# A change to a kernel

A Trainium2 kernel in raw Bass. Each change is traced through the code before it is run; then its result is given, and at the end why.

## The inputs

From the reference program:

~~~python
D_MODEL = 1024
BATCH = 1
SEQ = 128
DEPTH = 2
DEC_BATCH = 1
DEC_SEQ = 256
PAST_LEN = 128
F32 = jnp.float32
GRID_W = 64
BLOCK = 128
ROPE_BASE = 10000.0
NEG = -1e30
LN_EPS = 1e-5
RMS_EPS = 1e-6
HY_W = 256
HY_BANDS = 16
HY_EMB = 1 + 2 * HY_BANDS
HY_FFN = 64
HY_SIN_FREQ = 1.0
HY_FAST_DECAY = 0.3
HY_SLOW_DECAY = 1.5
HY_TARGET = 1e-2
WIN_HEADS = 4
WIN_KV_HEADS = 2
WIN_HD = 64
WINDOW = 128
RET_HEADS = 4
RET_DK = 64
RET_DV = 128
MLA_HEADS = 4
MLA_Q_LORA = 256
MLA_KV_LORA = 128
MLA_NOPE = 64
MLA_ROPE = 32
MLA_V = 64
N_EXPERTS = 16
N_GROUPS = 4
TOP_K = 2
D_EXPERT = 256
ROUTE_SCALE = 2.5
N_BRANCH = 4
ALPHA = (2.0 * DEPTH) ** 0.25
BETA = (8.0 * DEPTH) ** -0.25
COL_SIZES = (3 * HY_W,
             WIN_HEADS * WIN_HD, WIN_KV_HEADS * WIN_HD, WIN_KV_HEADS * WIN_HD,
             RET_HEADS * RET_DK, RET_HEADS * RET_DK, RET_HEADS * RET_DV, RET_HEADS * RET_DV,
             MLA_Q_LORA, MLA_KV_LORA, MLA_ROPE,
             N_BRANCH * D_MODEL)
~~~

The reference program's inputs, by name, type and shape:

~~~text
x_prompt: float32 [1, 128, 1024]
x_sample: float32 [1, 256, 1024]
cache_win_k: float32 [1, 2, 128, 2, 64]
cache_win_v: float32 [1, 2, 128, 2, 64]
cache_mla_ckv: float32 [1, 2, 128, 128]
cache_mla_krope: float32 [1, 2, 128, 32]
state_ret_fwd: float32 [1, 2, 4, 64, 128]
state_ret_bwd: float32 [1, 2, 4, 64, 128]
c: float32 [1, 1024]
c_ctx: float32 [1024]
w_ada: float32 [2, 1024, 6144]
b_ada: float32 [2, 6144]
w_in: float32 [2, 1024, 7328]
hy_conv_w: float32 [2, 3, 768]
hy_conv_b: float32 [2, 768]
hy_w1: float32 [2, 33, 64]
hy_b1: float32 [2, 64]
hy_w2: float32 [2, 64, 64]
hy_b2: float32 [2, 64]
hy_w3: float32 [2, 64, 1024]
hy_bias: float32 [2, 2, 256]
win_sink: float32 [2, 4]
ret_decay_fwd: float32 [2, 4]
ret_decay_bwd: float32 [2, 4]
mla_q_norm: float32 [2, 256]
mla_kv_norm: float32 [2, 128]
mla_w_uq: float32 [2, 256, 384]
mla_w_ukv: float32 [2, 128, 512]
w_br_a: float32 [2, 256, 1024]
w_br_b: float32 [2, 256, 1024]
w_br_c: float32 [2, 512, 1024]
w_br_d: float32 [2, 256, 1024]
w_out: float32 [2, 1024, 1024]
ln1_g: float32 [2, 1024]
ln1_b: float32 [2, 1024]
ln2_g: float32 [2, 1024]
ln2_b: float32 [2, 1024]
router_w: float32 [1024, 16]
router_b: float32 [16]
moe_w_gate: float32 [2, 16, 1024, 256]
moe_w_up: float32 [2, 16, 1024, 256]
moe_w_down: float32 [2, 16, 256, 1024]
~~~

## The kernel

This version passes the check below. Parts that the changes do not touch are left out, as marked.

~~~python
import math
from contextlib import ExitStack
import numpy as np
import concourse.bass as bass
from concourse import mybir
F32 = mybir.dt.float32
F32R = mybir.dt.float32r
ALU = mybir.AluOpType
ACT = mybir.ActivationFunctionType
AX = mybir.AxisListType
P = 128
D = 1024
DT = D // P
DEPTH = 2
LP, LS = 128, 256
TOK = LP + LS
NT = TOK // P
# ... lines 18 to 27 left out
N_EXPERTS, N_GROUPS, D_EXPERT = 16, 4, 256
# ... lines 29 to 43 left out
ADA_UNITS = 2
ADA_BLOCKS = 6 * D // (ADA_UNITS * P)
ADA_FIRST = 2 * D // (ADA_UNITS * P)
EARLY_BLOCKS = 14
EARLY_UNITS = ADA_UNITS * EARLY_BLOCKS
EARLY_ROUND, EARLY_LOADS = 8, 8
EARLY_JOBS = (EARLY_UNITS - EARLY_ROUND) // 4
# ... lines 51 to 75 left out
def stages(layer):
# ... lines 77 to 139 left out
    s += [("g1", [], [f"g1{c}{h}" for c in range(2) for h in range(2)]),
          ("out", [f"out{k}" for k in range(DT)], [f"out{t}{h}" for t in range(NT) for h in range(2)]),
          ("h2T", [], [f"h2T{d}" for d in range(DT)])]
# ... lines 143 to 147 left out
    s += [] if layer else [(f"xr{i}", [], [f"xr{i}"]) for i in range(2, EARLY_JOBS)] + [
        ("xc1", [], ["xc1"])]
# ... lines 150 to 152 left out
IN_UNITS = ([f"hy{i}" for i in range(6)] + ["rk0", "rk1", "rq0", "rq1"] + [f"rv{i}" for i in range(4)]
# ... lines 154 to 157 left out
class Layer:
    def __init__(self, layer):
        self.stages = stages(layer)
        self.units = [u for _, us, _ in self.stages for u in us]
        self.jobs = [j for _, _, js in self.stages for j in js]
        self.unit_at = {u: i for i, u in enumerate(self.units)}
        self.units_before = [len(self.units[s::MIX_SLOTS]) if s < MIX_SLOTS else 0 for s in range(MOE_SLOTS)]
        self.job_at = {j: i for i, j in enumerate(self.jobs)}
        self.jobs_before = [len(self.jobs[b::BANKS]) for b in range(BANKS)]
        self.split_at = self.split_stages()
        for (at, _, _), (then, _, _), (later, _, _) in zip(self.stages, self.stages[1:], self.stages[2:]):
            if at.startswith("gate") and then[0] == "p":
                self.split_at[later] = self.split_at.pop(at) + self.split_at[later]
# ... lines 171 to 185 left out
        return at
LAYERS = [Layer(l) for l in range(DEPTH)]
assert SPLIT_UNITS == [u for u in LAYERS[1].units if u in IN_UNITS]
FILL_STAGE = {"rg0": 2, "pB0": 4, "rt": 4, "cn": 3}
FILL_TILE, FILL_EXPERT = 22, 16
CAP = [min(TOK, TOP_K * TOK // (r + 1)) for r in range(N_EXPERTS)]
DENSE = (0, 1)
SMALL = (11, 12, 13, 14, 15)
FULL = tuple(r for r in range(N_EXPERTS) if r not in DENSE + SMALL)
HALF = P // 2
assert all(CAP[r] <= HALF for r in SMALL)
ORDER = [0, 11, 10, 2, 12, 5, 3, 13, 9, 4, 14, 6, 8, 15, 7, 1]
FIRST, LAST = ORDER[0], ORDER[-1]
# ... lines 199 to 240 left out
    for before, r, after in zip(ORDER[1:], ORDER[2:-1], ORDER[3:]):
        s += [("gu", r, 0), ("tr", before)] + turned(after) + [("gu", r, 1), ("dn", before)]
    before = ORDER[-2]
# ... lines 244 to 279 left out
    for step in STEPS:
# ... lines 281 to 400 left out
def build(nc, x_in, cond, units_ada, units_in, units_br, units_out, units_moe, params, hy_w3, ln_rows, router_w,
# ... lines 402 to 404 left out
    with ExitStack() as ctx:
# ... lines 406 to 428 left out
        GR = sb("GR", [P, 6144])
# ... lines 430 to 453 left out
        split_at = [mixers_at]
# ... lines 455 to 526 left out
        lnr2 = region(R1, 8448, 2, D)
# ... lines 528 to 577 left out
        early_rows = [GR[:, 2048:3072], mixers[:, 11264:11776]] + [prm[:, 400 + 512 * i:912 + 512 * i] for i in range(EARLY_JOBS - 1)]
        early_loaded = [raw_sem(f"early_loaded{i}") for i in range(EARLY_LOADS)]
        early_used = raw_sem("early_used")
        early_rows_ready = raw_sem("early_rows_ready")
        early_mod_ready = raw_sem("early_mod_ready")
        b_early_ready = raw_sem("b_early_ready")
        now = [LAYERS[0]]
        slot_loaded = [raw_sem(f"slot_loaded{s}") for s in range(MOE_SLOTS)]
        layer_free = raw_sem("layer_free")
        filled = [raw_sem(f"bank_filled{b}") for b in range(BANKS)]
        drained = [raw_sem(f"bank_drained{b}") for b in range(BANKS)]
        per_layer = {}
        def sem(name, increments):
            s = raw_sem(name)
            per_layer[name] = increments
            return s
# ... lines 594 to 644 left out
        rows_ready = sem("rows_ready", 48)
        lnr_ready = sem("lnr_ready", 16)
        arg_ready = sem("arg_ready", 2)
# ... lines 648 to 654 stand in the diff
        taps_ready = sem("taps_ready", 6)
        K_ready = sem("K_ready", 6)
# ... lines 657 to 692 left out
        x2_ready = raw_sem("x2_ready")
        outs_stored = sem("outs_stored", 6 * 16)
        def settle(eng):
            eng.sem_inc(settled, 1)
        def bank(job):
            return now[0].job_at[job] % BANKS
        def filling(l, job):
            return l * JOBS_LAYER[bank(job)] + JOBS_LAYER[bank(job)] + now[0].job_at[job] // BANKS + 2
        def draining(l, job):
            return l * JOBS_LAYER[bank(job)] + now[0].job_at[job] // BANKS + 1
# ... lines 703 to 764 left out
        def _(sp):
# ... lines 766 to 842 left out
            sp.wait_ge(x2_ready, NT * (DEPTH - 1) + 1)
            sp.dma_start(y_prompt, X[:, 0, :]).then_inc(y_stored, 16)
            sp.wait_ge(x2_ready, NT * (DEPTH - 1) + 2)
            sp.dma_start(y_sample[:, 0, :], X[:, 1, :]).then_inc(y_stored, 16)
            sp.wait_ge(x2_ready, NT * (DEPTH - 1) + 3)
# ... lines 848 to 851 left out
        def _(pe):
            for b in range(BANKS):
                pe.sem_inc(drained[b], 1)
                pe.sem_inc(filled[b], JOBS_LAYER[b] + 1)
            pe.sem_inc(gu_used, per_layer["gu_used"])
            pe.sem_inc(layer_free, 1)
            pe.wait_ge(cst_ready, 32)
            pe.wait_ge(cond_ready, 1)
            for l in range(DEPTH):
# ... lines 861 to 871 left out
                def early_columns(job, n, source):
                    o = psum[:, bank(job), :]
                    for j in range(source.shape[1] // P):
                        i = mm(o[:, 2 * (n + j):2 * (n + j) + 2], source[:, j * P:(j + 1) * P], const("row_sel"),
                               start=True, stop=True)
                    return i
                def project(u, job):
# ... lines 879 to 881 left out
                    pe.wait_ge(drained[bank(job)], draining(l, job))
# ... lines 883 to 891 left out
                def project_rows(us, job):
                    for half, u in enumerate(us):
# ... lines 894 to 896 left out
                        for t in range(NT):
                            if half == 0:
                                pe.wait_ge(drained[bank(f"{job}{t}")], draining(l, f"{job}{t}"))
# ... lines 900 to 911 left out
                def turn_rows(job, parts):
                    pe.wait_ge(drained[bank(job)], draining(l, job))
# ... lines 914 to 922 left out
                def dft(order):
                    pe.wait_ge(vtok_ready, nth(l, vtok_ready, 3 * order + 3))
                    for f in range(FT):
                        pe.wait_ge(drained[bank(f"U{order}{f}")], draining(l, f"U{order}{f}"))
# ... lines 927 to 935 left out
                def idft(order, name):
                    pe.wait_ge(Yc_ready, nth(l, Yc_ready, order + 1))
                    pe.wait_ge(Ys_ready, nth(l, Ys_ready, order + 1))
                    for ct in range(2):
                        pe.wait_ge(drained[bank(f"{name}{ct}")], draining(l, f"{name}{ct}"))
# ... lines 941 to 948 left out
                def modulation(us, job):
                    pe.wait_ge(drained[bank(job)], draining(l, job))
# ... lines 951 to 963 left out
                def modulation_columns(n):
                    pe.wait_ge(mod_rows_ready, nth(l, mod_rows_ready, turn(l, n) + 1))
                    pe.wait_ge(drained[bank(f"m{n}")], draining(l, f"m{n}"))
# ... lines 967 to 971 left out
                def rows_of(job, col, ready):
                    wait_mod(pe, l, ready)
                    for c in range(2):
                        for h in range(2):
                            pe.wait_ge(drained[bank(f"{job}{c}{h}")], draining(l, f"{job}{c}{h}"))
# ... lines 977 to 981 left out
                def attend_scores(n, t):
                    for h in range(HEADS):
                        pe.wait_ge(drained[bank(f"s{n}{t}{h}")], draining(l, f"s{n}{t}{h}"))
# ... lines 985 to 1002 left out
                def attend_out(n, t):
                    pe.wait_ge(PT_ready, nth(l, PT_ready, (0 if n == "B" else 12) + 4 * t + 4))
                    pe.wait_ge(drained[bank(f"o{n}{t}")], draining(l, f"o{n}{t}"))
# ... lines 1006 to 1022 left out
                def fill(job, n, columns, free=True):
                    if free:
                        pe.wait_ge(drained[bank(job)], draining(l, job))
                    moving = condS[:].rearrange("p a b -> p (a b)")[:, 0:columns.stop - columns.start]
                    for _ in range(n):
                        mm(psum[:, bank(job), columns], ident, moving, start=True, stop=True, skip_group_check=True)
                for name, us, js in now[0].stages:
                    if name in FILL_STAGE and (l or name not in ("rt", "cn")):
                        fill(js[0], FILL_STAGE[name], slice(0, 256))
                    if name == "fil1":
                        pe.wait_ge(prm_ready, nth(l, prm_ready, 16))
                        pe.wait_ge(cst_rest_ready, 48)
                        pe.wait_ge(drained[bank("fil1")], draining(l, "fil1"))
# ... lines 1036 to 1043 left out
                    elif name == "fil2":
                        pe.wait_ge(sin_ready, nth(l, sin_ready, 1))
                        pe.wait_ge(drained[bank("fil2")], draining(l, "fil2"))
# ... lines 1047 to 1050 left out
                    elif name in ("hT", "h2T"):
                        xn = xn1 if name == "hT" else xn2
                        for t in range(NT):
                            pe.wait_ge(xn_ready, nth(l, xn_ready, (0 if name == "hT" else NT) + t + 1))
                            for d in range(DT):
                                if t == 0:
                                    pe.wait_ge(drained[bank(js[d])], draining(l, js[d]))
# ... lines 1058 to 1061 left out
                            if name == "h2T" and t == 0 and l == 0:
                                for n in range(EARLY_ROUND):
                                    early_modulation(n, psum[:, n, TOK:512]).then_inc(early_used, 1)
                                pe.wait_ge(early_rows_ready, 1)
                            elif t == 0 and l:
                                fill(js[0], FILL_TILE, slice(TOK, 512), free=False)
                    elif name == "xc0":
                        pe.wait_ge(drained[bank(name)], draining(l, name))
                        early_columns(name, 0, early_rows[0]).then_inc(filled[bank(name)], 1)
                    elif name[:2] == "xr":
                        pe.wait_ge(drained[bank(name)], draining(l, name))
                        for n in range(4):
                            i = early_modulation(EARLY_ROUND + 4 * int(name[2:]) + n,
                                                 psum[:, bank(name), n * P:(n + 1) * P])
                        i.then_inc(filled[bank(name)], 1)
                    elif name == "xc1":
                        pe.wait_ge(drained[bank(name)], draining(l, name))
                        for n in range(EARLY_JOBS):
                            pe.wait_ge(early_rows_ready, 2 + n)
                            i = early_columns(name, 4 * n, early_rows[1 + n])
                        i.then_inc(filled[bank(name)], 1)
                    elif name == "fil3":
                        pe.wait_ge(sin_ready, nth(l, sin_ready, 2))
                        pe.wait_ge(rows_ready, nth(l, rows_ready, 48))
                        for t in range(FT):
                            for o in range(2):
                                pe.wait_ge(drained[bank(f"fil3{t}{o}")], draining(l, f"fil3{t}{o}"))
                                mm(psum[:, bank(f"fil3{t}{o}"), :], fb[0:HY_FFN, t * P:(t + 1) * P],
                                        w3[0:HY_FFN, o * 512:(o + 1) * 512], start=True, stop=True).then_inc(filled[bank(f"fil3{t}{o}")], 1)
                    elif name == "K":
                        pe.wait_ge(taps_ready, nth(l, taps_ready, 6))
                        for f in range(FT):
                            for cs, taps in ((0, hs), (1, hd)):
                                job = "K" + "cs"[cs] + str(f)
                                pe.wait_ge(drained[bank(job)], draining(l, job))
# ... lines 1097 to 1104 left out
                    elif name == "hy":
                        for i6 in range(6):
                            project(f"hy{i6}", f"hy{i6}")
# ... lines 1108 to 1130 left out
                    elif name.startswith("ra"):
# ... lines 1132 to 1136 left out
                        pe.wait_ge(drained[bank(f"ra{h}a")], draining(l, f"ra{h}a"))
# ... lines 1138 to 1140 left out
                        pe.wait_ge(drained[bank(f"ra{h}b")], draining(l, f"ra{h}b"))
                        o = psum[:, bank(f"ra{h}b"), :]
                        mm(o[:, 0:LS], rk[p, j, LP + P:TOK], rq[p, j, LP:TOK], start=True, stop=True).then_inc(filled[bank(f"ra{h}b")], 1)
                    elif name.startswith("ro"):
# ... lines 1145 to 1153 left out
                        pe.wait_ge(drained[bank(f"ro{h}")], draining(l, f"ro{h}"))
# ... lines 1155 to 1165 left out
                    elif name == "rs":
                        pe.wait_ge(kd_ready, nth(l, kd_ready, 1))
                        for x in range(2):
                            pe.wait_ge(drained[bank("rs" + "fb"[x])], draining(l, "rs" + "fb"[x]))
# ... lines 1170 to 1174 left out
                    elif name == "qkrot":
                        pe.wait_ge(qB_raw, nth(l, qB_raw, 2))
                        pe.wait_ge(kB_raw, nth(l, kB_raw, 1))
                        pe.wait_ge(drained[bank("pq")], draining(l, "pq"))
# ... lines 1179 to 1182 left out
                        pe.wait_ge(drained[bank("pk")], draining(l, "pk"))
# ... lines 1184 to 1193 left out
                    elif name == "qD":
                        pe.wait_ge(dT_ready, nth(l, dT_ready, 3))
                        for h in range(HEADS):
                            pe.wait_ge(drained[bank(f"qD{h}")], draining(l, f"qD{h}"))
# ... lines 1198 to 1202 left out
                    elif name == "rK":
                        pe.wait_ge(krr_ready, nth(l, krr_ready, 1))
                        pe.wait_ge(drained[bank("rK")], draining(l, "rK"))
# ... lines 1206 to 1209 left out
                    elif name == "kD":
                        for h in range(HEADS):
                            pe.wait_ge(drained[bank(f"kD{h}")], draining(l, f"kD{h}"))
# ... lines 1213 to 1216 left out
                    elif name == "vD":
                        for x in range(2):
                            pe.wait_ge(drained[bank(f"vD{x}")], draining(l, f"vD{x}"))
# ... lines 1220 to 1225 left out
                    elif name == "rD":
                        pe.wait_ge(qD_ready, nth(l, qD_ready, 4))
                        for x in range(2):
                            pe.wait_ge(drained[bank(f"rD{x}")], draining(l, f"rD{x}"))
# ... lines 1230 to 1256 left out
                    elif name.startswith("br"):
# ... lines 1258 to 1269 left out
                        for b, n in enumerate((2, 2, 4, 2)):
                            pe.wait_ge(drained[bank(f"br{d}{b}")], draining(l, f"br{d}{b}"))
# ... lines 1272 to 1279 left out
                    elif name == "out":
                        pe.wait_ge(merged_ready, nth(l, merged_ready, 8))
                        for j in js:
                            pe.wait_ge(drained[bank(j)], draining(l, j))
# ... lines 1284 to 1308 left out
                    elif name == "rt":
                        pe.wait_ge(hT_even, nth(l, hT_even, 8))
                        pe.wait_ge(hT_odd, nth(l, hT_odd, 8))
                        pe.wait_ge(drained[bank("rt")], draining(l, "rt"))
                        o = psum[:, bank("rt"), :]
                        settle(pe)
                        for k in range(DT):
                            r = slice(GROUP * (k % GROUPS), GROUP * (k % GROUPS + 1))
# ... lines 1317 to 1319 left out
                    elif name == "rl":
                        pe.wait_ge(rt_rows_ready, nth(l, rt_rows_ready, 1))
                        pe.wait_ge(drained[bank("rl")], draining(l, "rl"))
# ... lines 1323 to 1331 left out
                    elif name == "cn":
# ... lines 1333 to 1335 left out
                        pe.wait_ge(drained[bank("cn")], draining(l, "cn"))
# ... lines 1337 to 1356 left out
                    return slot(s), None
# ... lines 1358 to 1364 stand in the diff
                        pe.wait_ge(xs_low_ready, nth(l, xs_low_ready, len(SMALL_ROWS)))
# ... lines 1366 to 1368 left out
                    for j in (2 * part, 2 * part + 1):
                        hi, lo = unit_ready((r, j))
                        for t, (at, _, _, _) in enumerate(TILES[r]):
                            b = bank(jobs[t])
                            if j == 0:
                                pe.wait_ge(drained[b], draining(l, jobs[t]))
                            for kk in range(2):
# ... lines 1376 to 1386 left out
                                w = slice(kk * 512, (kk + 1) * 512)
# ... lines 1388 to 1400 left out
                def down(r):
                    w = [unit_ready((r, 4 + f)) for f in range(2)]
                    for t in range(len(TILES[r])):
                        n = TILE_AT[(r, t)] % NT
                        if r in SMALL:
                            job = f"dn{r}.{t}0"
                            pe.wait_ge(hidT_f_ready, nth(l, hidT_f_ready, sum(q in SMALL for q in ORDER[:ORDER.index(r) + 1])))
                            pe.wait_ge(drained[bank(job)], draining(l, job))
# ... lines 1409 to 1416 left out
                        for h in range(2):
                            job = f"dn{r}.{t}{h}"
                            pe.wait_ge(drained[bank(job)], draining(l, job))
                            o, c = psum[:, bank(job), :], slice(h * 512, (h + 1) * 512)
                            for f in range(2):
# ... lines 1422 to 1424 left out
                                i = mm(o, hidT_lo[:, n, f, :], hi[:, c], start=False, stop=f == 1 and r != LAST,
                                       skip_group_check=True)
                            if r == LAST:
                                pe.wait_ge(acc_ready, nth(l, acc_ready, t + 1))
# ... lines 1429 to 1435 left out
                for step in STEPS:
                    if step[0] == "gu":
# ... lines 1438 to 1441 left out
                        down(step[1])
                    elif step[0] == "xt":
                        turn_tile(step[1])
                    elif step[0] == "g2":
                        rows_of("g2", 40, ADA_BLOCKS)
        @block.gpsimd
        def _(pool):
            def one_layer(l):
                def product_s(order):
# ... lines 1451 to 1454 left out
                    o = slice(order * HYC, (order + 1) * HYC)
# ... lines 1456 to 1459 left out
                now[0] = LAYERS[l]
                if l:
                    for t in range(NT):
                        pool.wait_ge(x2_ready, NT * (l - 1) + t + 1)
# ... lines 1464 to 1466 left out
                pool.sem_inc(x_free, 1)
# ... lines 1468 to 1480 left out
                for name, us, js in now[0].stages:
# ... lines 1482 to 1566 left out
                pool.dma_start(lnr2, ln_rows[l, :, 2:4, :]).then_inc(ln2_ready, 16)
# ... lines 1568 to 1581 left out
        def _(act):
# ... lines 1583 to 1589 left out
            def rsqrt(a, b, value):
                if value is not None:
                    act.wait_ge(var_ready, value)
                F(rstd[:, a:b], mv[:, a:b, 1], ACT.Ln)
                act.drain()
                return F(rstd[:, a:b], rstd[:, a:b], ACT.Exp, scale=-0.5)
            def next_var():
                var_turn[0] += 1
                return nth(l, var_ready, var_turn[0])
            def plain_norm(xn, t, value, own_sums=False):
                if own_sums:
                    act.wait_ge(var_ready, value)
# ... lines 1602 to 1609 left out
                rsqrt(NT + t, NT + t + 1, value)
# ... lines 1611 to 1615 left out
            def statistics(t):
                act.wait_ge(sum_ready, nth(l, sum_ready, t + 1))
                F(xn1[:, t, :], X[:, t, :], ACT.Copy, scale=-1.0 / D, accum_out=nmean[:, t, 0:1])
                act.drain()
                v = mv[:, t, 1:2]
                F(xn1[:, t, :], X[:, t, :], ACT.Square, bias=nmean[:, t, 0:1], accum_out=v)
                act.drain()
                F(v, v, ACT.Copy, scale=1.0 / D, bias=LN_EPS)
                act.drain()
                rsqrt(t, t + 1, None).then_inc(rstd_ready, 1)
            def norms_of_mixers():
                load_ln_exp()
                rsqrt(0, 1, next_var()).then_inc(rstd_ready, 1)
                plain_norm(xn2, 0, next_var(), own_sums=True)
                rsqrt(1, 2, next_var()).then_inc(rstd_ready, 1)
                rsqrt(2, 3, next_var()).then_inc(rstd_ready, 1)
                if l == 0:
                    act.wait_ge(early_used, EARLY_ROUND)
                    F(early_rows[0].rearrange("p (a b) -> p a b", a=EARLY_ROUND), psum[:, :, TOK:512], ACT.Copy)
                    act.drain().then_inc(early_rows_ready, 1)
                plain_norm(xn2, 1, next_var(), own_sums=True)
                plain_norm(xn2, 2, next_var())
            def norms_of_experts():
# ... lines 1639 to 1647 stand in the diff
                if d >= 4:
                    act.wait_ge(merged_ready, nth(l, merged_ready, d - 3))
# ... lines 1650 to 1659 left out
            def silu_gate(r):
                for t, job in enumerate(step_jobs(("gu", r, 0))):
# ... lines 1662 to 1666 left out
                        F(sg[:, 0:P], psum[:, bank(job), 0:P], ACT.Silu)
                    else:
# ... lines 1669 to 1676 stand in the diff
                    act.wait_ge(filled[bank(job)], filling(l, job))
                    if n >= NT:
# ... lines 1679 to 1686 left out
            def take_turned(x):
                jobs = step_jobs(("xt", x))
                if x[0] == "s":
                    at, n = rows_of_tile(x)
                    act.wait_ge(filled[bank(jobs[0])], filling(l, jobs[0]))
                    F(xs[:, 0:4, at:at + n], psum[:, bank(jobs[0]), :].rearrange("p (a b) -> p a b", a=4)[:, :, 0:n],
                      ACT.Copy).then_inc(drained[bank(jobs[0])], 1)
# ... lines 1694 to 1699 left out
                for half, job in enumerate(jobs):
# ... lines 1701 to 1704 left out
            def scale_back(t):
                act.wait_ge(weights_ready, nth(l, weights_ready, 1))
                act.wait_ge(rows_back[t], nth(l, rows_back[t], 32))
                F(back_rows[0][:, t, :], back_rows[0][:, t, :], ACT.Identity, scale=wab[:, 0, t:t + 1])
                act.drain().then_inc(scaled_ready, 1)
# ... lines 1710 to 1721 left out
            for l in range(DEPTH):
                var_turn[0] = NT
                now[0] = LAYERS[l]
# ... lines 1725 to 1731 left out
                def high_of_out(k):
                    act.wait_ge(slot_loaded[slot_of(f"out{k}")], loading(l, f"out{k}"))
# ... lines 1734 to 1740 stand in the diff
                        wait_read(act, l, SPLIT_UNITS[n - 2])
                    elif l:
                        wait_place_of_layer_before(act, l, MIX_SLOTS + n)
                    F(u_hi[:, n % 2, :], ring[:, slot_of(u), :, :].rearrange("p a b -> p (a b)"), ACT.Copy)
                    act.drain().then_inc(u_hi_ready, 1)
# ... lines 1746 to 1748 left out
                def take_early_rows(n):
                    job = f"xr{n}"
                    act.wait_ge(filled[bank(job)], filling(l, job))
                    F(early_rows[1 + n], psum[:, bank(job), :], ACT.Copy).then_inc(drained[bank(job)], 1)
# ... lines 1753 to 1759 stand in the diff
                        if n in (first, first + 1):
# ... lines 1761 to 1767 left out
                    elif name in ("hT", "h2T"):
                        wait_mod(act, l, ADA_FIRST if name == "hT" else ADA_BLOCKS)
                        s, sc = (0, 8) if name == "hT" else (24, 32)
                        for d in range(1, DT, 2):
                            act.wait_ge(filled[bank(js[d])], filling(l, js[d]))
                            o = psum[:, bank(js[d]), :]
                            h = h32 if name == "hT" else h2
# ... lines 1775 to 1779 left out
                            if name == "h2T":
                                continue
                            act.wait_ge(hT_even, nth(l, hT_even, (0 if name == "hT" else 4) + d // 2 + 1))
# ... lines 1783 to 1785 left out
                        if name == "h2T":
# ... lines 1787 to 1863 left out
                    elif name.startswith("ro"):
                        load_ln_exp()
                        rsqrt(0, NT, next_var()).then_inc(rstd_ready, 1)
# ... lines 1867 to 1882 left out
                    elif name[:2] in ("pB", "pD"):
# ... lines 1884 to 1888 left out
                        if name == "pB0":
# ... lines 1890 to 1899 left out
                            rsqrt(0, 2 * NT, None).then_inc(rstd_ready, 1)
# ... lines 1901 to 1963 left out
                for n, step in enumerate(STEPS):
                    for u in ROUNDED_AT[n]:
                        high_part(u)
                    if step[0] == "gu" and step[2] == 1:
# ... lines 1968 to 1971 left out
                        take_turned(step[1])
# ... lines 1973 to 1979 stand in the diff
                norms_of_experts()
        @block.vector
        def _(dve):
# ... lines 1983 to 1985 left out
            def variance(t, row):
                for h in range(2):
                    V.bn_stats(stats[:, t, h, :], X[:, t, h * 512:(h + 1) * 512])
                dve.drain()
                V.bn_aggr(mv[:, row, :], stats[:, t, :, :].rearrange("p a b -> p (a b)"))
                dve.drain()
                V.tensor_scalar(mv[:, row, 1:2], mv[:, row, 1:2], LN_EPS, None, ALU.add)
                if row >= NT:
                    V.tensor_scalar(nmean[:, t, 0:1], mv[:, row, 0:1], -1.0, None, ALU.mult)
                dve.drain().then_inc(var_ready, 1)
# ... lines 1996 to 2010 left out
            def product_c(order):
                dve.wait_ge(U_ready, nth(l, U_ready, 3 * order + 3))
                dve.wait_ge(K_ready, nth(l, K_ready, 6))
                o = slice(order * HYC, (order + 1) * HYC)
# ... lines 2015 to 2019 left out
            def scaled_sum(js, gbc, t):
                for h in range(2):
                    c = slice(h * 512, h * 512 + 512)
# ... lines 2023 to 2030 left out
            def norm_rows(t, rows, by_act=False):
                norm_turn[0] += 1
                dve.wait_ge(rstd_ready, nth(l, rstd_ready, norm_turn[0]))
                if by_act:
                    V.scalar_tensor_tensor(out=X[:, t, :], in0=X[:, t, :], scalar=nmean[:, t, 0:1], in1=rows[:, 0, :],
                                           op0=ALU.add, op1=ALU.mult)
                else:
                    V.scalar_tensor_tensor(out=X[:, t, :], in0=X[:, t, :], scalar=mv[:, t, 0:1], in1=rows[:, 0, :],
                                           op0=ALU.subtract, op1=ALU.mult)
                dve.drain()
                V.scalar_tensor_tensor(out=X[:, t, :], in0=X[:, t, :], scalar=rstd[:, t:t + 1],
                                       in1=rows[:, 1, :], op0=ALU.mult, op1=ALU.add)
                dve.drain()
            def add_back(t):
                dve.wait_ge(rows_back[t], nth(l, rows_back[t], 32))
                dve.wait_ge(scaled_ready, nth(l, scaled_ready, t + 1))
                V.scalar_tensor_tensor(out=back_rows[0][:, t, :], in0=back_rows[1][:, t, :], scalar=wab[:, 1, t:t + 1],
                                       in1=back_rows[0][:, t, :], op0=ALU.mult, op1=ALU.add)
                dve.drain().then_inc(acc_ready, 1)
# ... lines 2050 to 2060 left out
            def last_sum(t):
                for h in range(2):
                    job = f"dn{LAST}.{t}{h}"
# ... lines 2064 to 2069 left out
            def update_of_mixers(js):
                scaled_sum(js, g1bc, 0)
                variance(0, 0)
                norm_rows(0, lnr)
                dve.sem_inc(var_ready, 1)
                scaled_sum(js, g1bc, 1)
                variance(1, 1)
                scaled_sum(js, g1bc, 2)
                variance(2, 2)
                norm_rows(1, lnr)
                dve.sem_inc(var_ready, 1)
                norm_rows(2, lnr)
                variance(2, NT + 2)
# ... lines 2083 to 2105 stand in the diff
                V.tensor_tensor(rest(s), slot(s),
                                w_hi[:, m % HI_SLOTS, :].bitcast(F32), ALU.subtract)
                dve.drain().then_inc(w_lo_ready, 1)
            def hidden(r):
                for t, job in enumerate(step_jobs(("gu", r, 0))):
# ... lines 2111 to 2119 left out
                    elif r == LAST:
# ... lines 2121 to 2124 left out
                    else:
                        V.tensor_tensor(hid[n % 3][:, :].rearrange("p (a b) -> p a b", a=2),
                                        psum[:, bank(job), :].rearrange("p (a x b) -> p a x b", a=2, x=2)[:, :, 1, :],
# ... lines 2128 to 2135 stand in the diff
                    dve.wait_ge(hidT_hi_ready, nth(l, hidT_hi_ready, rounded_tiles(r, t)))
                    V.tensor_tensor(hidT_lo[:, n, :, :].rearrange("p a b -> p (a b)"), psum[:, bank(job), 0:2 * P],
# ... lines 2138 to 2140 left out
            def take_turned(x):
                jobs = step_jobs(("xt", x))
                if x[0] == "s":
                    at, n = rows_of_tile(x)
                    dve.wait_ge(filled[bank(jobs[1])], filling(l, jobs[1]))
                    V.tensor_copy(xs[:, 4:8, at:at + n], psum[:, bank(jobs[1]), :].rearrange(
                        "p (a b) -> p a b", a=4)[:, :, 0:n]).then_inc(drained[bank(jobs[1])], 1)
# ... lines 2148 to 2151 left out
                for half, job in enumerate(jobs):
                    dve.wait_ge(xg_hi_ready, nth(l, xg_hi_ready, 2 * i + half + 1))
                    k = slice(4 * half, 4 * half + 4)
# ... lines 2155 to 2158 left out
            def take_out(r):
                for t in range(len(TILES[r])):
# ... lines 2161 to 2165 left out
                    c = slice(0, 512) if r in SMALL else slice(512, 1024)
                    V.tensor_copy(out_rows[:, i % 2, c], psum[:, bank(job), :]).then_inc(drained[bank(job)], 1)
                    dve.drain().then_inc(out_dve, 1)
            for t in range(NT):
                variance(t, NT + t)
            for l in range(DEPTH):
                norm_turn[0] = 0
                now[0] = LAYERS[l]
                def early_columns(job, at, n):
                    dve.wait_ge(filled[bank(job)], filling(l, job))
                    V.tensor_tensor(modT[1][:, at:at + n, :], psum[:, bank(job), 0:2 * n].rearrange("p (a b) -> p a b", b=2),
                                    b_early[:, at:at + n].rearrange("p (a b) -> p a b", b=1).to_broadcast([P, n, 2]),
                                    ALU.add).then_inc(drained[bank(job)], 1)
                    dve.drain().then_inc(early_mod_ready, 1)
# ... lines 2180 to 2195 left out
                    dve.drain().then_inc(x_split, 1)
                def low_of_h2(d):
# ... lines 2198 to 2204 stand in the diff
                                    u_hi[:, n % 2, :].bitcast(F32), ALU.subtract)
                    dve.drain().then_inc(u_lo_ready, 1)
# ... lines 2207 to 2213 stand in the diff
                        m = modT[l][:, at:at + ADA_UNITS, :]
# ... lines 2215 to 2224 left out
                    elif name in ("hT", "h2T"):
                        s, sc = (0, 8) if name == "hT" else (24, 32)
                        for d in range(0, DT, 2):
                            dve.wait_ge(filled[bank(js[d])], filling(l, js[d]))
                            o = psum[:, bank(js[d]), :]
                            h = h32 if name == "hT" else h2
# ... lines 2231 to 2235 left out
                            if name == "hT" and d >= 2:
                                low_of_input(d - 2)
                                low_of_input(d - 1)
                        if name == "hT":
# ... lines 2240 to 2250 left out
                    elif name == "fil3":
                        dve.wait_ge(rows_ready, nth(l, rows_ready, 48))
                        for j in js:
# ... lines 2254 to 2257 left out
                            c = slice(o * HYC, (o + 1) * HYC)
# ... lines 2259 to 2261 left out
                    elif name == "hy":
                        dve.wait_ge(prm_ready, nth(l, prm_ready, 16))
                        dve.wait_ge(cst_rest_ready, 48)
# ... lines 2265 to 2271 stand in the diff
                            V.tensor_scalar(z, o[:, 0:TOK], cw[:, n, 1:2], part("conv_b")[:, n:n + 1], ALU.mult, ALU.add)
# ... lines 2273 to 2282 left out
                    elif name in ("vT", "uT"):
                        for t in range(NT):
                            dve.wait_ge(filled[bank(f"{name}{t}")], filling(l, f"{name}{t}"))
                            V.tensor_copy(vtok[:, t, :], psum[:, bank(f"{name}{t}"), 0:HYC]).then_inc(drained[bank(f"{name}{t}")], 1)
                            dve.drain().then_inc(vtok_ready, 1)
                    elif name == "rv1":
                        product_c(0)
                    elif name == "xc1":
                        early_columns(name, EARLY_ROUND, EARLY_UNITS - EARLY_ROUND)
                    elif name == "rg0":
                        if l == 0:
                            dve.wait_ge(b_early_ready, 16)
                            V.tensor_scalar(b_early[:, DT:2 * DT], b_early[:, DT:2 * DT], 1.0, None, ALU.add)
# ... lines 2296 to 2341 left out
                    elif name.startswith("ro"):
# ... lines 2343 to 2352 left out
                        dve.drain().then_inc(var_ready, 1)
# ... lines 2354 to 2361 left out
                        dve.wait_ge(rstd_ready, nth(l, rstd_ready, norm_turn[0]))
# ... lines 2363 to 2375 left out
                    elif name == "qkrot":
# ... lines 2377 to 2383 left out
                        dve.sem_inc(drained[bank("pq")], 1)
# ... lines 2385 to 2395 left out
                    elif name in ("cq", "ck"):
                        for t in range(NT):
# ... lines 2398 to 2401 left out
                            else:
# ... lines 2403 to 2405 left out
                                dve.sem_inc(vB_ready, 1)
                    elif name[:2] in ("sB", "sD"):
# ... lines 2408 to 2438 left out
                        if name == "sB1":
                            norm_turn[0] += 1
                            dve.wait_ge(rstd_ready, nth(l, rstd_ready, norm_turn[0]))
# ... lines 2442 to 2631 left out
                def slot_weights():
# ... lines 2633 to 2647 left out
                    dve.sem_inc(weights_ready, 1)
                for u in ROUNDED_AT[-1]:
                    low_part(u)
                for i, step in enumerate(STEPS):
                    for u in ROUNDED_AT[i]:
                        low_part(u)
                    if step[0] == "gu" and step[2] == 1:
                        hidden(step[1])
                    elif step[0] == "tr" and step[1] not in SMALL:
                        low_of_hidden(step[1])
# ... lines 2658 to 2664 stand in the diff
                        for t in range(NT):
                            first_sum(t)
                    elif step == ("dn", LAST):
                        pass
                    elif step[0] == "dn":
                        take_out(step[1])
                    if step == ("gu", FIRST, 1):
# ... lines 2672 to 2674 left out
                dve.sem_inc(layer_free, 1)
def kernel(**inputs):
# ... lines 2677 to 2689 left out
    hy, wq, wk, wv, rq, rk, rv, rg, cq, ck, kr, g = (w_in[:, :, at[i]:at[i + 1]] for i in range(12))
# ... lines 2691 to 2693 left out
    arrays = {
        "units_ada": k_tiles(a["w_ada"]),
        "units_in": np.concatenate([k_tiles(np.concatenate([hy, rk, rq], 2)), k_halves(rv), k_halves(rg),
# ... lines 2697 to 2707 left out
    gu = np.stack([a[n].reshape(DEPTH, N_EXPERTS, DT, P, 2, P) for n in ("moe_w_gate", "moe_w_up")], 5)
    gu = gu.reshape(DEPTH, N_EXPERTS, 4, 2, P, 512).transpose(0, 1, 2, 4, 3, 5).reshape(DEPTH, N_EXPERTS, 4, P, D)
# ... lines 2710 to 2772 left out
~~~

## The check

Each version is built for the chip and then run in the instruction-level simulator with its race detector on. The run must end, and the outputs must be finite and agree with the reference within bounds. A version can fail by a data race, a semaphore race, a deadlock, NaN or inf, wrong values, a read of memory that it has not written, or a refusal by the build. The simulator fills memory that was never written with NaN and refuses most reads of bytes that still belong to an earlier tile.

## Change 1, to the kernel above

~~~diff
--- before.py
+++ after.py
@@ -648,7 +648,7 @@
         sin_ready = sem("sin_ready", 2)
         var_ready = sem("var_ready", 14)
         rstd_ready = sem("rstd_ready", 11)
-        acc_ready, sum_ready = sem("acc_ready", NT), sem("sum_ready", 2)
+        acc_ready, sum_ready = sem("acc_ready", NT), sem("sum_ready", NT)
         xn_ready = sem("xn_ready", 2 * NT)
         mod_ready = sem("mod_ready", ADA_BLOCKS)
         hT_even, hT_odd = sem("hT_even", 8), sem("hT_odd", 8)
@@ -1358,7 +1358,8 @@
                 def gate_up(r, part):
                     jobs = step_jobs(("gu", r, 0))
                     if r == FIRST and part == 0:
-                        fill(jobs[0], FILL_EXPERT, slice(0, 256))
+                        if l:
+                            fill(jobs[0], FILL_EXPERT, slice(0, 256))
                         pe.wait_ge(x_hi_ready, nth(l, x_hi_ready, 2 * DT))
                         pe.wait_ge(h_split, nth(l, h_split, DT))
                     elif r == SMALL[0] and part == 0:
@@ -1639,9 +1640,13 @@
                 load_ln_exp()
                 statistics(0)
                 statistics(1)
-                rsqrt(2, 3, next_var()).then_inc(rstd_ready, 1)
+                statistics(2)
                 if l < DEPTH - 1:
                     plain_norm(xn1, 0, next_var(), own_sums=True)
+                    now[0] = LAYERS[l + 1]
+                    for u in now[0].split_at["hT"]:
+                        high_of_unit(l + 1, u)
+                    now[0] = LAYERS[l]
                     plain_norm(xn1, 1, next_var())
                     plain_norm(xn1, 2, next_var())
             def take_gate(d, b):
@@ -1669,8 +1674,6 @@
                         F(sg[:, :].rearrange("p (a b) -> p a b", a=2),
                           psum[:, bank(job), :].rearrange("p (a x b) -> p a x b", a=2, x=2)[:, :, 0, :], ACT.Silu)
                     act.drain().then_inc(silu_ready, 1)
-                    if r == LAST and t == 0:
-                        scale_back(0)
             def take_hidden(r):
                 for t, job in enumerate(step_jobs(("tr", r))):
                     n = TILE_AT[(r, t)]
@@ -1734,7 +1737,7 @@
                     F(u_hi[:, k, :] if k < 2 else o_hi[:, k - 2, :],
                       ring[:, slot_of(f"out{k}"), :, :].rearrange("p a b -> p (a b)"), ACT.Copy)
                     act.drain().then_inc(o_hi_ready, 1)
-                def high_of_unit(u):
+                def high_of_unit(l, u):
                     n = SPLIT_UNITS.index(u)
                     act.wait_ge(slot_loaded[slot_of(u)], loading(l, u))
                     if n >= 2:
@@ -1753,7 +1756,8 @@
                     act.drain().then_inc(early_rows_ready, 1)
                 for name, us, js in now[0].stages:
                     for u in now[0].split_at.get(name, []):
-                        high_of_unit(u)
+                        if l == 0 or name != "hT":
+                            high_of_unit(l, u)
                     if name[0] == "a":
                         n = int(name[1:])
                         first = EARLY_BLOCKS if l else ADA_FIRST
@@ -1973,7 +1977,7 @@
                     elif step[0] == "g2":
                         take_rows("g2", g2bc, g2_ready)
                     elif step[0] == "back":
-                        for t in range(1, NT):
+                        for t in range(NT):
                             scale_back(t)
                     elif step[0] == "dn" and step[1] not in SMALL + DENSE:
                         take_out(step[1])
@@ -2083,23 +2087,19 @@
             def update_of_experts():
                 for t in range(NT):
                     last_sum(t)
-                    if t < 2:
-                        dve.sem_inc(sum_ready, 1)
-                variance(2, 2)
+                    dve.sem_inc(sum_ready, 1)
+                for t in range(NT):
+                    norm_rows(t, lnr2, by_act=True)
+                    if t == 0 and l < DEPTH - 1:
+                        dve.sem_inc(var_ready, 1)
+                    dve.sem_inc(x2_ready, 1)
                 if l < DEPTH - 1:
-                    norm_rows(0, lnr2, by_act=True)
-                    dve.sem_inc(var_ready, 1)
-                    dve.sem_inc(x2_ready, 1)
-                    norm_rows(1, lnr2, by_act=True)
-                    dve.sem_inc(x2_ready, 1)
                     variance(1, NT + 1)
-                    norm_rows(2, lnr2)
-                    dve.sem_inc(x2_ready, 1)
                     variance(2, NT + 2)
-                else:
-                    for t in range(NT):
-                        norm_rows(t, lnr2, by_act=t < 2)
-                        dve.sem_inc(x2_ready, 1)
+                    now[0] = LAYERS[l + 1]
+                    for u in now[0].split_at["hT"]:
+                        low_of_unit(l + 1, u)
+                    now[0] = LAYERS[l]
             def low_part(u):
                 m, s = ROUND_AT[u], expert_slot(u)
                 dve.wait_ge(w_hi_ready, nth(l, w_hi_ready, m + 1))
@@ -2128,8 +2128,6 @@
                                         sg[:, :].rearrange("p (a b) -> p a b", a=2),
                                         ALU.mult).then_inc(drained[bank(job)], 1)
                     dve.drain().then_inc(hid_ready, 1)
-                    if r == LAST and t == 1:
-                        add_back(0)
             def low_of_hidden(r):
                 for t, job in enumerate(step_jobs(("tr", r))):
                     n = TILE_AT[(r, t)] % NT
@@ -2198,7 +2196,7 @@
                     dve.wait_ge(x_hi_ready, nth(l, x_hi_ready, DT + d + 1))
                     V.tensor_tensor(h_lo[:, d, :], h2[:, d, :], h_hi[:, d, :].bitcast(F32), ALU.subtract)
                     dve.drain().then_inc(h_split, 1)
-                def low_of_unit(u):
+                def low_of_unit(l, u):
                     n = SPLIT_UNITS.index(u)
                     dve.wait_ge(u_hi_ready, nth(l, u_hi_ready, n + 1))
                     V.tensor_tensor(ring_lo[:, slot_of(u), :], ring[:, slot_of(u), :, :].rearrange("p a b -> p (a b)"),
@@ -2207,7 +2205,8 @@
                 for name, us, js in now[0].stages:
                     if name != "hy":
                         for u in now[0].split_at.get(name, []):
-                            low_of_unit(u)
+                            if l == 0 or name != "hT":
+                                low_of_unit(l, u)
                     if name[0] == "m":
                         n = int(name[1:])
                         at = ADA_UNITS * n
@@ -2265,7 +2264,7 @@
                         cw = part("conv_w").rearrange("p (a b) -> p a b", a=6)
                         for n in range(6):
                             if n < len(now[0].split_at["hy"]):
-                                low_of_unit(now[0].split_at["hy"][n])
+                                low_of_unit(l, now[0].split_at["hy"][n])
                             dve.wait_ge(filled[bank(js[n])], filling(l, js[n]))
                             o = psum[:, bank(js[n]), :]
                             z = zc[:, n, :]
@@ -2658,7 +2657,7 @@
                     elif step[0] == "xt":
                         take_turned(step[1])
                     elif step[0] == "back":
-                        for t in range(1, NT):
+                        for t in range(NT):
                             add_back(t)
                     elif step == ("dn", FIRST):
                         dve.wait_ge(g2_ready, nth(l, g2_ready, 4))
~~~

### Trace

1. Hunks in order.
 - 648: `sum_ready` per-layer count goes from 2 to NT = 3; `var_ready` 14 and `rstd_ready` 11 are unchanged context.
 - 1358: PE's `fill` before the FIRST expert runs only for l = 1 (bank of `jobs[0]`).
 - 1639: ACT's `norms_of_experts` replaces `rsqrt(2, 3, next_var())` by `statistics(2)`, and runs layer l+1's `hT` unit splits after tile 0's norm (`u_hi`, `ring`, `u_hi_ready`).
 - 1669, 1973: `scale_back(0)` moves from the LAST gate to step `back`.
 - 1734, 1753: `high_of_unit` takes `l`; the `hT` stage skips it for l = 1.
 - 2083: DVE's `update_of_experts` drops `variance(2, 2)`, increments `sum_ready` three times, reorders the norms and does the early `low_of_unit` calls.
 - 2128, 2658: `add_back(0)` moves likewise.
 - 2198, 2207, 2265: `low_of_unit` takes `l`; same skip.

2. `sum_ready`. `statistics(t)` waits `nth(l, sum_ready, t + 1)`, and DVE increments after each `last_sum(t)`. Three increments per layer against the constant 3: layer 0 waits 1, 2, 3 and layer 1 waits 4, 5, 6. The new constant matches. It also shows what the second argument of `sem(name, increments)` means: the number of increments a layer makes, by which `nth` offsets the next layer.

3. The conditional fill. Does dropping it lose the wait on the bank? `gate_up` still has `if j == 0: pe.wait_ge(drained[b], draining(l, jobs[t]))`, so the bank's order stays. The fill itself carried no printed increment. Nothing else hangs on it.

4. `rstd_ready`. Per layer ACT increments: four `ro` heads (RET_HEADS = 4), one at `pB0`, three in `norms_of_mixers`, three in `norms_of_experts`. 4 + 1 + 3 + 3 = 11. After the change the last three come from `statistics(0)`, `(1)`, `(2)`, still 11. DVE's `norm_rows` uses turns 9, 10, 11 in tile order, as ACT produces them. This count holds.

5. `scale_back` and `add_back`. Order 0, 1, 2 is kept on both engines: `scale_back(t)` increments `scaled_ready`, `add_back(t)` waits t+1 and increments `acc_ready`, and PE's `down(LAST)` waits t+1. The place of `back` in STEPS is left out; with all three tiles in one step the counts still agree.

6. `var_ready`, which loses a producer. In the passing code, layer 0's DVE increments are: three from `for t in range(NT): variance(t, NT + t)` before the layers; four from `ro` (`dve.drain().then_inc(var_ready, 1)` once a head); six in `update_of_mixers` (variance(0,0), `sem_inc`, variance(1,1), variance(2,2), `sem_inc`, variance(2, NT+2)). That is 13. Then `variance(2, 2)` in `update_of_experts` gives 14, matching the constant. The three that follow (`sem_inc`, variance(1, NT+1), variance(2, NT+2)) are layer 1's first three. ACT's consumers agree: `var_turn[0] = NT` skips three, `ro` takes turns 4 to 7, the mixers take 8 to 13, the experts' `rsqrt(2, 3, next_var())` took 14, and the plain norms took 15 to 17.

7. The same after the change, layer 0. DVE reaches 13 after the mixers. In `update_of_experts` the three sums make no `var_ready` increment; after `norm_rows(0)` the `sem_inc` makes 14; variance(1, 4) makes 15; variance(2, 5) makes 16. ACT's `norms_of_experts` now has no `next_var()` before the plain norms, so they wait 14, 15, 16. Layer 0 is consistent and does not stop here on this semaphore.

8. Layer 1. ACT sets `var_turn[0] = NT` = 3. Its first `next_var()` is in the `ro` branch: `rsqrt(0, NT, next_var())` waits `nth(1, var_ready, 4)`, which with the constant 14 is 14 + 4 = 18. DVE stands at 16 and gives 17 after the first head's statistics. Can anything make 18? Printed increments between are only the next head's. In the same `ro` branch, DVE then waits `dve.wait_ge(rstd_ready, nth(l, rstd_ready, norm_turn[0]))`, which is 11 + 1 = 12. ACT gives 12 only after its wait for 18. So DVE waits on ACT's rstd and ACT waits on DVE's second head: a cycle on every schedule. The lines of `nth` and part of the `ro` branch are left out, but step 2 and the exact fit of 14 and 11 in the passing code support this reading.

9. Could the end of layer 0 fail earlier? ACT calls `high_of_unit(l + 1, u)` with `now[0] = LAYERS[l + 1]`, so slot, bank and loading use layer 1's tables, and `now[0]` is restored. The first two units also call `wait_place_of_layer_before(act, l, MIX_SLOTS + n)`, whose body is left out. DVE's `low_of_unit(l + 1, u)` waits `u_hi_ready` from ACT before DVE reaches `dve.sem_inc(layer_free, 1)`; whether SP's load of those units waits on `layer_free` is left out. If it did, that would also be a hang.

10. Data in the reordered norm. ACT's `statistics(2)` writes `nmean[:, 2, 0:1]`, and `norm_rows(2, by_act=True)` reads it after rstd 11. variance(2, 5) rewrites it later on DVE, after the drain in `norm_rows`. `xn1[:, 2, :]` is scratch on ACT, and `plain_norm(xn1, 2)` writes it later on the same engine. For tile 0 the own-sums norm waits 14, given after the norm of X[:, 0]. No unordered access shows.

11. Weighing. `sum_ready` was updated for its new count, but `var_ready` keeps 14 while a layer now makes 13 increments. Layer 0 should run; in layer 1 the first retention head should leave ACT waiting for 18 with DVE stopped at 17. The forecast is a deadlock, certain on every schedule as far as the printed lines show, ahead of anything merely possible.

Verdict before the run: it deadlocks (chance of passing: 4 in 100).

### Result

The version deadlocked.

~~~text
DeadlockException: Deadlock detected!
simulate(): machine quiescent with 9 timeline(s) still parked — deadlock:
  Core 0: ACT waits for DVE, DVE waits for ACT.
  Core 0: ACT is stuck at I-13400 (Activation, kernel.py:1594): var_ready (Sem199) is 17 and must be >= 18. DVE I-16855 (Drain, just before kernel.py:2356) would add 1, but comes 25 instructions after I-16825, where DVE is stuck; 8 more instructions would add to it.
  Core 0: DVE is stuck at I-16825 (TensorScalarPtr, kernel.py:2364): rstd_ready (Sem200) is 11 and must be >= 12. ACT I-13402 (Activation, kernel.py:1596) would add 1, but comes 2 instructions after I-13400, where ACT is stuck; 10 more instructions would add to it.
  Core 0: PE is stuck at I-7872 (EventSemaphore, just before kernel.py:1156): AT_ready (Sem222) is 5 and must be >= 6. DVE I-16834 (Drain, just before kernel.py:2019) would add 1, but comes 7 instructions after I-16825, where DVE is stuck; 2 more instructions would add to it.
  Core 0: SP is stuck at I-1170 (DMACopy, kernel.py:790): bank_filled0 (Sem122) is 105 and must be >= 106. PE I-7912 (Matmult, kernel.py:890) would add 1, but comes 37 instructions after I-7872, where PE is stuck; 32 more instructions would add to it.
  Core 0: PL is stuck at I-11282 (EventSemaphore, just before kernel.py:1496): kout_ready (Sem231) is 1 and must be >= 2. 
~~~

## Trying a fix

Steps 6 to 8 already found this fault: the change removed `variance(2, 2)`, so a layer makes 13 `var_ready` increments. With the constant 14, ACT waits for 18 while `var_ready` is 17, and DVE waits for `rstd_ready` 12 at 11. The constant has to become 13.

~~~diff
--- before.py
+++ after.py
@@ -647,5 +647,5 @@
         arg_ready = sem("arg_ready", 2)
         sin_ready = sem("sin_ready", 2)
-        var_ready = sem("var_ready", 14)
+        var_ready = sem("var_ready", 13)
         rstd_ready = sem("rstd_ready", 11)
         acc_ready, sum_ready = sem("acc_ready", NT), sem("sum_ready", NT)
~~~

Layer 1's first retention wait becomes 13 + 4 = 17, the value DVE has already reached. Its mixers end at 26 on both engines, and layer 0's waits of 14 to 16 have no offset and stay. `sum_ready` at 3 and `rstd_ready` at 11 fit as printed. What remains is a hidden fault later in layer 1, such as the new write of `xn1[:, 2, :]` by `statistics(2)` over bytes whose other uses are left out; a pass is likely. Chance of passing: 88 in 100.

The patched version passed the check.

The run confirms that 13 lets both layers end in the simulator with the race detector on; the patched version was not run on a chip. The patch cures the fault. It changes one declared count, adds no wait and gives up no part of the change. The pass does not test by itself any one of the other hunks, such as the reordered norms or the early splits, and it prints no semaphore value.

## Why change 1 failed

The rule is that the number in `sem(name, increments)` has to equal the increments that belong to one layer that another follows, since the next layer's waits are offset by it. The three increments of `var_ready` made ahead, before the layers and again at the end of layer 0, belong to the layer whose waits skip them. The rule comes from the code's counts and the message; the body of `nth` is not printed. Before the change, `variance(2, 2)` supplied the 14th increment. A chip would hang too (not run): the Trainium skill's page "Debugging Trainium Hangs" lists unsatisfiable semaphore waits as a cause.

The trace in hindsight. The forecast was right, and steps 6 to 8 decided it. The message prints the 17, the 18 and the 11; the 13 and the 16 come from the code. Step 8 rested on the left-out body of `nth` and part of the `ro` branch; the message confirms its reading, and so does the pass of the patched version. Step 9 left open whether `wait_place_of_layer_before` or `layer_free` stops the early splits. They did not: in the failing run ACT and DVE are both parked in layer 1's retention heads, and the patched version ends. The place of `back` in STEPS, unseen in step 5, stopped neither layer.

To carry over. When a change adds or removes increments of a per-layer semaphore, recount that layer's increments against the declared per-layer number, and test the first wait of the next layer, since the first layer can run clean.
